# A change to a kernel

A Trainium2 kernel in raw Bass. Each change is traced through the code before it is run; then its result is given, and at the end why.

## The inputs

From the reference program:

~~~python
D_MODEL = 1024
BATCH = 1
SEQ = 256
DEPTH = 2
CHUNK = 64
Q_BLOCK = 128
EPS = 1e-6
ML_HEADS = 4
ML_HD = 256
ML_W = ML_HEADS * ML_HD
ML_CONV = 4
GLA_HEADS = 4
GLA_DK = 64
GLA_DV = 128
GLA_WK = GLA_HEADS * GLA_DK
GLA_W = GLA_HEADS * GLA_DV
GLA_RANK = 16
GLA_TAU = 16.0
DSA_HEADS = 4
DSA_HD = 128
DSA_W = DSA_HEADS * DSA_HD
IDX_HEADS = 8
IDX_DIM = 64
TOPK_MAX = 256
REL_BUCKETS = 32
REL_MAX_DIST = 128
D_MIX = ML_W + GLA_W + DSA_W
COLUMN_LAYOUT = (
    ('ml_q', ML_W), ('ml_k', ML_W), ('ml_v', ML_W), ('ml_o', ML_W), ('ml_z', ML_W),
    ('ml_i', ML_HEADS), ('ml_f', ML_HEADS),
    ('gla_q', GLA_WK), ('gla_k', GLA_WK), ('gla_v', GLA_W), ('gla_a', GLA_RANK), ('gla_r', GLA_W),
    ('dsa_q', DSA_W), ('dsa_k', DSA_W), ('dsa_v', DSA_W), ('dsa_z', DSA_W),
    ('idx_q', IDX_HEADS * IDX_DIM), ('idx_k', IDX_DIM), ('idx_w', IDX_HEADS),
)
N_IN = sum(width for _, width in COLUMN_LAYOUT)
DEPTH_2 = 1
D_FF = 2816
A_HEADS = 8
A_HEAD_DIM = 64
def setup_inputs(seed=0):
    out = dict(first_inputs(seed))
    for name, value in second_inputs(seed + 1).items():
        if name != "x":
            out[name + "_2"] = value
    return out
def setup_inputs(seed=0):
    import zlib
    import numpy as np
    out = dict(_drawn_inputs(seed))
    spreads = {}
    factors = {'ml_conv_b': 6.504,
     'ml_b_i': 64.0,
     'ml_norm_g': 4.247,
     'gla_b_a': 8.0,
     'gla_norm_g': 6.184,
     'dsa_q_g': 8.0,
     'dsa_k_g': 8.0,
     'rel_bias': 3.843,
     'ffn1_norm_2': 3.202,
     'mix_norm_2': 3.166,
     'gmlp_ln_g_2': 8.0,
     'gmlp_ln_b_2': 51.002,
     'gmlp_b_s_2': 4.285,
     'b_gate_2': 8.0,
     'ffn2_norm_2': 3.488}
    for name, (base, spread) in spreads.items():
        noise = np.random.default_rng([zlib.crc32(name.encode()), seed]).standard_normal(out[name].shape)
        drawn = base * np.exp(spread * noise) if base else spread * noise
        out[name] = jnp.asarray(drawn.astype(out[name].dtype))
    for name, factor in factors.items():
        out[name] = (out[name] * factor).astype(out[name].dtype)
    return out
~~~

## The kernel

This version passes the check below. Parts that the changes do not touch are left out, as marked.

~~~python
from contextlib import ExitStack
import numpy as np
import concourse.bass as bass
from concourse import mybir
F32 = mybir.dt.float32
F32R = mybir.dt.float32r
I32 = mybir.dt.int32
ALU = mybir.AluOpType
ACT = mybir.ActivationFunctionType
AX_X = mybir.AxisListType.X
P = 128
D = 1024
T = 256
KT = D // P
LAYERS = 2
EPS = 1e-6
RAW = 5
RING = 5
SLOT = 1024
R_IK, R_IQ, R_DQ, R_DK, R_GQ, R_GK, R_GV, R_DV = 1, 2, 6, 8, 10, 12, 14, 16
R_MQ, R_MV, R_DZ, R_GR, R_MO, R_MZ, R_END = 18, 34, 38, 42, 46, 54, 62
DQ_SLOT = 6
MQ_SLOT = 26
GATED = R_END - R_DZ
IN_SLOTS, OUT_SLOTS = 74, 16
EARLY, M_EARLY = 6, 8
# ... lines 27 to 29 left out
FFN_TILES = 2816 // P
FFN_SLOTS = 3 * FFN_TILES
MIX_IN_SLOTS, GATE_SLOTS, BRANCH_SLOTS, MIX_OUT_SLOTS = 20, 16, 8, 8
# ... lines 33 to 35 left out
MIX_OUT_AT = BRANCH_AT + BRANCH_SLOTS
FFN2_AT = MIX_OUT_AT + MIX_OUT_SLOTS
# ... lines 38 to 72 left out
C_ID, C_ONE, C_TRI = 0, P, 2 * P
# ... lines 74 to 78 left out
YS = 4
V_G, V_MG, V_GG, V_DQ, V_DK, V_GAINS = 0, 8, 16, 20, 21, 22
V_CW, V_CB, V_GB, V_BI, V_BF, V_WA = 22, 86, 102, 104, 105, 106
V_END = V_WA + 256
U_F1, U_MIX, U_F2, U_FIN, U_GAINS, U_B = 0, 8, 16, 24, 32, 32
U_END = U_B + 16
# ... lines 85 to 89 left out
N_UPDATES = 4
FINAL = LAYERS + 3
# ... lines 92 to 99 left out
def build(nc, d, out):
    ctx = ExitStack()
    with ctx:
# ... lines 103 to 107 left out
        ring = sb("ring", [P, RING, 2, SLOT], F32R)
# ... lines 109 to 112 left out
        gains2 = sb("gains2", [P, U_END])
# ... lines 114 to 117 left out
        ys = sb("ys", [P, YS, 2, T], F32R)
        var = sb("var", [P, 1024])
        rms = sb("rms", [P, 1024])
        iw = sb("iw", [P, 2, 8])
# ... lines 122 to 135 left out
        gs = sb("gs", [P, 3, 512])
# ... lines 137 to 146 left out
        wa = rden[:, :]
        tiny = sb("tiny", [P, 1])
        y = sb("y", [P, 16, T])
        xn = y[:, 0:8, :]
        rows = mq[:, 6, :]
        scaled = ex[:, 2:4, :]
        sqs = y[:, 8:16, :].rearrange("p a t -> p (a t)")
# ... lines 154 to 174 left out
        ps = [ctx.enter_context(nc.psum_tensor(f"ps{b}", [P, 512], F32)) for b in range(8)]
        var_ps, rms_ps = ps[7][:, 0:T], ps[7][:, T:2 * T]
# ... lines 177 to 183 left out
        bias_rows = nc.dram_tensor("bias_rows", [4, P, HOT], F32)
        ident = const[:, C_ID:C_ID + P]
        ones = const[:, C_ONE:C_ONE + P]
# ... lines 187 to 193 stand in the diff
        conv_out conv_e mqk_in ms mp mnum num_ev den den_sq hsq hssq hvar hrms
        sum_out x_new ffn_e ffn_h a_ps a_max a_e a_p a_T a_T_ev a_pv a_pv_ev
        at_done wT_in wT_cut ln_in ge_t ge_e ge_done ln_v ln_r vln sg sg_done mo_e merged stored""".split()
        S = {n: sem(n) for n in names}
# ... lines 198 to 200 left out
        def both(r):
            return r.rearrange("p (o t) -> p o t", o=1).broadcast_to((P, 2, T))
        block = ctx.enter_context(nc.Block())
        @block.sync
        def _(sp):
            def fetch(g, slot):
                p = g % LAYER_SLOTS
                if g < FFN1_AT and DQ_SLOT <= p < DQ_SLOT + 8:
                    first, q = slot - (p - DQ_SLOT) % 4, (p - DQ_SLOT) % 4
# ... lines 210 to 212 left out
                else:
                    sp.dma_start(raw[:, g % RAW, :], d["w"][slot]).then_inc(slot_in[g % RAW], 16)
            sp.dma_start(par[:, V_G:V_MG], d["par"][0][:, V_G:V_MG]).then_inc(S["g_in"], 16)
            fetch(0, 0)
            sp.dma_start(x[:, 4:KT, :], d["x"][:, 4:KT, :]).then_inc(x_in[1], 16)
            for g in range(1, RAW):
                fetch(g, g)
            sp.dma_start(const[:, C_LEV:], d["const"][:, C_LEV:]).then_inc(S["rest_in"], 16)
            sp.dma_start(par2[:], d["par2"]).then_inc(S["par2_in"], 16)
            def load_forget_weights(it):
                if it:
                    sp.wait_ge(S["gl_ps"], it)
                sp.dma_start(wa[64:80, :], d["par"][it][0:16, V_WA:V_END]).then_inc(S["wa_in"], 16)
            sp.wait_ge(S["pads"], 3)
# ... lines 227 to 235 left out
            def load_bias(it):
                sp.wait_ge(S["bias_out"], 16)
                sp.wait_ge(S["dvar"], it * 2 + 1)
                for u, (h0, nh, n, first) in enumerate(((0, 4, P, T - 1), (0, 2, T, P - 1), (2, 2, T, P - 1))):
                    src = bass.AP(bias_rows, h0 * P * HOT + first, [[HOT - 1, P], [P * HOT, nh], [1, n]])
                    sp.dma_start(biasm[:, u, :].rearrange("p (h n) -> p h n", h=nh), src)\
                        .then_inc(S["bias_in"], 16)
            for g in range(RAW, TOTAL_SLOTS):
                if g in (BIAS_AT, LAYER_SLOTS + BIAS_AT):
                    load_bias(g // LAYER_SLOTS)
                if g == LAYER_SLOTS:
# ... lines 247 to 259 stand in the diff
        def _(pool):
            step = Steps(pool, S["pool_steps"])
            def split(p, reg=0, per=0):
                g = p + RING
                if not on_vector(p):
                    pool.wait_ge(S["hi"], reg * per + (g + 1))
                    for a in range(0, SLOT, SLOT // 2):
                        part = slice(a, a + SLOT // 2)
                        last = pool.tensor_tensor(ring[:, g % RING, 1, part], raw[:, g % RAW, part],
                                                  ring[:, g % RING, 0, part].bitcast(F32), ALU.subtract)
# ... lines 270 to 275 left out
            pool.memset(wa[:], 0.0).then_inc(S["pads"], 1)
# ... lines 277 to 287 left out
            for it in range(LAYERS):
                def decay_mask(h):
                    pool.wait_ge(S["dec_e"], it * 4 + h + 1)
                    pool.tensor_tensor(dec[:, h, 0:P], dec[:, h, 0:P], tri, ALU.mult)
                    pool.tensor_tensor(dec[:, h, 2 * P:3 * P], dec[:, h, 2 * P:3 * P], tri,
                                       ALU.mult).then_inc(S["dec_m"], 1)
                def level_keys(lv):
# ... lines 295 to 298 left out
                    def first(ap):
# ... lines 300 to 317 left out
            def ffn(at):
                for p in range(at, at + FFN_SLOTS):
                    if p + RING < TOTAL_SLOTS:
                        split(p)
            ffn(FFN1_AT)
            pool.wait_ge(S["par2_in"], 16)
            wT = dec[:, :, :].rearrange("p a n -> p (a n)")[:, 0:1024].rearrange("p (g i) -> p g i", g=8)
            for p in range(MIX_AT, FFN2_AT):
                split(p)
                g = p - MIX_AT - 14
                if g == 0:
                    pool.wait_ge(S["wT_in"], 16)
# ... lines 330 to 338 stand in the diff
        def _(act):
            step = Steps(act, S["act_steps"])
            act.dma_start(x[:, 0:4, :], d["x"][:, 0:4, :]).then_inc(x_in[0], 16)
# ... lines 342 to 347 left out
            def inverse_root(n, v, r, ready, count, done):
                act.wait_ge(ready, count)
                step(act.activation(r, v, ACT.Ln))
                act.activation(r, r, ACT.Exp, scale=-0.5).then_inc(done, 1)
# ... lines 352 to 354 left out
            def split(p, reg=0, per=0):
                g = p + RING
                if p >= 0:
# ... lines 358 to 367 stand in the diff
                for k in ks:
                    if n is None:
                        act.wait_ge(x_in[k // 4], 16)
                    else:
                        act.wait_ge(S["x_new"], n * N_UPDATES + (k // 2 + 1))
                    act.activation(xs[:, k, 0, :], x[:, k, :], ACT.Identity, scale=g[:, col + k:col + k + 1])\
                        .then_inc(S["u_hi"], 1)
            def factor(n):
                inverse_root(n, var_ps, rms[:, 0:T], S["var0"], n + 1, S["rms0"])
            def norm(n, g, col, used):
                for k in range(KT):
                    act.wait_ge(S["x_f"], n * (KT // 2) + (k // 2 + 1))
                    if k < KT - 1:
                        act.wait_ge(S["xs_free"], n * (KT - 1) + (k + 1))
                    else:
                        act.wait_ge(S["slots_used"], used)
                    act.activation(xs[:, k, 0, :], xn_ps(k), ACT.Identity, scale=g[:, col + k:col + k + 1])\
                        .then_inc(S["x_hi"], 1)
# ... lines 386 to 395 left out
            for h in range(4):
                act.wait_ge(S["bias_ps"], h + 1)
                act.activation(relu4[:, h, :], ps[4 + h][:, 0:HOT], ACT.Copy, scale=-1.0).then_inc(S["bias_sb"], 1)
# ... lines 399 to 402 left out
            for it in range(LAYERS):
                act.wait_ge(S["par_in"], it * 16 + 16)
                def row_results():
                    act.wait_ge(S["early"], it * EARLY + 1)
# ... lines 407 to 412 left out
                def evacuate(r):
# ... lines 414 to 425 left out
                    elif r < R_MV:
# ... lines 427 to 429 left out
                        ins = act.activation(ca[:, m % 2, :], src[:, 0:T], ACT.Identity,
                                             scale=par[:, V_CW + 4 * m + 3:V_CW + 4 * m + 4],
# ... lines 432 to 437 left out
                    else:
                        m = r - R_DZ
                        if R_MO <= r < R_MZ:
                            dst = src[:, T:2 * T]
                        else:
                            dst = ex[:, m % 4, :]
                            if m >= 4:
                                act.wait_ge(S["gated"], it * GATED + m - 3)
                        ins = act.activation(dst, src[:, 0:T], ACT.Tanh, scale=0.5)
                    ins.then_inc(S["evac"], 1)
                def gate_softplus():
                    act.wait_ge(S["gatef"], it + 1)
                    step(act.activation(gate[0:4, G_E, :], gate[0:4, G_E, :], ACT.Exp, scale=-1.0))
                    act.activation(gate[0:4, G_E, :], gate[0:4, G_E, :], ACT.Ln, bias=1.0).then_inc(S["gateln"], 1)
# ... lines 452 to 454 left out
                        bank = ps[4 + 2 * (p % 2) + e]
                        act.activation(bank[:, 0:384], bank[:, 0:384], ACT.Relu).then_inc(S["idx_relu"], 1)
# ... lines 457 to 463 stand in the diff
                    act.wait_ge(S["gl_abs"], it + 1)
                    step(act.activation(gs[:, 1, :], gs[:, 1, :], ACT.Exp, scale=-1.0))
                    act.activation(gs[:, 1, :], gs[:, 1, :], ACT.Ln, bias=1.0).then_inc(S["gl_ln"], 1)
                def decay_top(h):
                    act.wait_ge(S["rows"], it * 4 + h + 1)
                    act.activation(emr[:, h, :], ps[6 + h % 2][:, T:2 * T], ACT.Exp, scale=-1.0).then_inc(S["emr_in"], 1)
                def decay(h):
                    act.wait_ge(S["dec_d"], it * 4 + h + 1)
                    act.activation(dec[:, h, :], dec[:, h, :], ACT.Exp, scale=-1.0).then_inc(S["dec_e"], 1)
                def level_exp(lv):
# ... lines 474 to 477 left out
                    dst = gs[:, 2, :].rearrange("p (m n) -> p m n", n=n)
# ... lines 479 to 482 left out
                def across():
                    act.wait_ge(S["lev_ps"], it * (LEVELS + 1) + LEVELS + 1)
                    for e in range(2):
                        act.activation(gax[:, e, :, :].rearrange("p a t -> p (a t)"), ps[6 + e][:, 0:T],
                                       ACT.Copy).then_inc(S["levx_ev"], 1)
                def dsa_square(w, tt):
                    if w:
                        act.wait_ge(S["evac"], it * R_END + R_DK + tt + 1)
# ... lines 491 to 498 left out
                def dsa_across(w, c):
                    act.wait_ge(S["tokT"], it * 4 + 2 * w + c + 1)
                    dst = dqk[:, 4 * w + 2 * c:4 * w + 2 * c + 2, :].rearrange("p a t -> p (a t)")
# ... lines 502 to 624 left out
            act.wait_ge(S["x_new"], (LAYERS + 1) * N_UPDATES)
# ... lines 626 to 628 left out
            def ffn(at, n, h_done, last):
                def gate_tanh(f):
                    act.wait_ge(S["ffn_t"], h_done + f + 1)
                    act.activation(ex[:, f % 2, :], ex[:, 2 + f % 2, :], ACT.Tanh, scale=0.5)\
                        .then_inc(S["ffn_e"], 1)
                def product_hi(f):
                    act.wait_ge(S["ffn_h"], h_done + f + 1)
                    act.activation(ys[:, f % YS, 0, :], ca[:, f % 2, :], ACT.Copy).then_inc(S["y_hi"], 1)
                def next_split(p):
                    if p + RING < TOTAL_SLOTS:
                        split(p)
                def tile(f):
                    p = at + 4 + 3 * (f - 2)
                    gate_tanh(f)
                    next_split(p)
                    product_hi(f)
                    next_split(p + 1)
                    if p + 2 < at + FFN_SLOTS - 2:
                        next_split(p + 2)
                log_and_exp()
                split(at)
                factor(n)
                act.preload_act_table(ACT.Tanh)
                split(at + 1)
                gate_tanh(0)
                gate_tanh(1)
                split(at + 2)
                product_hi(0)
                split(at + 3)
                product_hi(1)
                for f in range(2, FFN_TILES):
                    tile(f)
# ... lines 661 to 668 stand in the diff
            def m_evacuate(r):
                done = MIX_AT + (r + 1 if r < 8 else 12 if r < 10 else 16 if r < 12 else r + 5)
                act.wait_ge(S["slots_used"], done)
                src = ps[r % 4]
                if r < 10:
                    ins = act.activation(dv[:, r - 8, :], src[:, :], ACT.Copy)
                elif r < 12:
                    ins = act.activation(gv[:, r - 10, :], src[:, :], ACT.Copy)
                elif r < 16:
                    ins = act.activation(y[:, r - 12, :], src[:, 0:T], ACT.Copy)
                else:
                    c, dst = r - 16, mq if r < 24 else dqk
# ... lines 681 to 689 left out
            def turned(h):
# ... lines 691 to 693 left out
                act.activation(pml[:, h % 2, :], ps[7][:, 0:384], ACT.Copy).then_inc(S["a_T_ev"], 1)
# ... lines 695 to 698 left out
            def gelu_tanh(c):
                act.wait_ge(S["ge_t"], c + 1)
                act.activation(gs[:, c % 2, :], gs[:, c % 2, :], ACT.Tanh, scale=GELU_B).then_inc(S["ge_e"], 1)
            def branch_hi(k):
                if k < 4:
                    act.wait_ge(S["a_pv_ev"], k + 1)
                else:
                    act.wait_ge(S["sg_done"], k - 3)
                    act.wait_ge(S["xs_free"], (LAYERS + 1) * (KT - 1) + k - 3)
# ... lines 708 to 726 left out
            for r in range(M_EARLY):
                act.wait_ge(S["early"], LAYERS * EARLY + r + 1)
                act.sem_inc(S["evac"], 1)
# ... lines 730 to 738 left out
            def merged(n):
                act.wait_ge(S["merged"], n + 1)
                if n >= YS:
                    act.wait_ge(S["slots_used"], MIX_OUT_AT + n - YS + 1)
                act.activation(ys[:, n % YS, 0, :], mq[:, n, :], ACT.Copy).then_inc(S["y_hi"], 1)
# ... lines 744 to 746 left out
            for n in range(YS):
                merged(n)
            split(BRANCH_AT + KT - 1)
            for n in range(KT):
                if n < KT - 1:
                    split(MIX_OUT_AT + n)
                if n + YS < KT:
                    merged(n + YS)
            early(4, par2, U_F2)
            squares(4)
# ... lines 757 to 766 stand in the diff
            tt, ts, stt = dve.tensor_tensor, dve.tensor_scalar, dve.scalar_tensor_tensor
            def flat(ap):
                return ap.rearrange("p a t -> p (a t)")
            def refine(v, r):
                step(tt(v, v, r, ALU.mult))
                step(tt(v, v, r, ALU.mult))
                step(stt(r, v, -3.0, r, ALU.add, ALU.mult))
            def mean_square(dst, src, n, done):
                ts(dst, src, 1.0 / n, EPS, ALU.mult, ALU.add).then_inc(done, 1)
            def split(p, reg=0, per=0):
                g = p + RING
# ... lines 778 to 781 left out
            def early_lo(n, g, col, first=False, ks=range(KT)):
                for k in ks:
                    dve.wait_ge(S["u_hi"], n * KT + (k + 1))
                    if first and k % 2 == 0:
                        dve.wait_ge(x_in[k // 4], 16)
                        dve.sem_inc(S["x_new"], 1)
                    stt(xs[:, k, 1, :], x[:, k, :], g[:, col + k:col + k + 1], xs[:, k, 0, :].bitcast(F32),
                        ALU.mult, ALU.subtract).then_inc(S["u_lo"], 1)
            def add_squares(n):
                for b in range(1, 4):
                    dve.wait_ge(S["sq"], n * 4 + b + 1)
# ... lines 793 to 796 left out
                ins.then_inc(S["sq_sum"], 1)
            def factor(n, copy=False):
                dve.wait_ge(S["ssq"], n + 1)
                mean_square(var_ps, ps[4][:, 0:T], D, S["var0"])
                dve.wait_ge(S["rms0"], n + 1)
                v, r = var_ps, rms[:, 0:T]
                step(tt(v, v, r, ALU.mult))
                step(tt(v, v, r, ALU.mult))
                if copy:
                    stt(rms_ps, v, -3.0, r, ALU.add, ALU.mult)
                step(stt(r, v, -3.0, r, ALU.add, ALU.mult))
# ... lines 808 to 828 left out
            def update_x(n, slots, by):
                for b in range(4):
                    if b < 3:
                        dve.wait_ge(S["sum_out"], n * 3 + b + 1)
                    else:
                        dve.wait_ge(S["slots_used"], slots)
                    dst = flat(x[:, 2 * b:2 * b + 2, :])
                    ins = stt(dst, ps[4 + b][:, :], by, dst, ALU.mult, ALU.add)
                    ins.then_inc(S["x_new"], 1)
                dve.wait_ge(S["x_new"], n * N_UPDATES + 2 * N_UPDATES)
# ... lines 839 to 855 left out
            for it in range(LAYERS):
# ... lines 857 to 867 left out
                def gate_abs():
                    evacuated(0)
                    stt(gate[0:4, G_E, :], gate[0:4, G_F, :], -1.0, gate[0:4, G_F, :], ALU.mult, ALU.max).then_inc(S["gatef"], 1)
                def gate_scan():
                    dve.wait_ge(S["gateln"], it + 1)
                    step(stt(gate[0:4, G_LF, :], gate[0:4, G_F, :], 0.0, gate[0:4, G_E, :], ALU.min, ALU.subtract))
                    step(dve.tensor_tensor_scan(gate[0:4, G_CUM, :], gate[0:4, G_LF, :], gate[0:4, G_LF, :], 0.0,
                                                ALU.add, ALU.min))
                    tt(gate[0:4, G_A, :], gate[0:4, G_I, :], gate[0:4, G_CUM, :], ALU.subtract).then_inc(S["arow"], 1)
                    dve.wait_ge(S["arow"], it * 3 + 1)
                    dve.tensor_tensor_scan(gate[0:4, G_M, :], gate[0:4, G_A, :], gate[0:4, G_A, :], 0.0,
                                           ALU.max, ALU.max).then_inc(S["arow"], 1)
                    dve.wait_ge(S["arow"], it * 3 + 2)
                    tt(gate[0:4, G_FM, :], gate[0:4, G_CUM, :], gate[0:4, G_M, :], ALU.add).then_inc(S["arow"], 1)
                def gate_columns():
                    dve.wait_ge(S["gateT"], it + 1)
                    dve.tensor_copy(aT[:, :, :], ps[4][:, 384:392].rearrange("p (t h) -> p t h", t=2))\
                        .then_inc(S["gateT_ev"], 1)
# ... lines 886 to 892 stand in the diff
                    for e in range(2):
                        h = 2 * p + e
                        dve.wait_ge(S["idx_relu"], it * 8 + h + 1)
                        for k, (a, b) in enumerate(((0, P), (P, 3 * P))):
                            src, w = ps[4 + 2 * (p % 2) + e][:, a:b], iw[:, k, h:h + 1]
                            if h == 0:
                                ins = ts(score[:, a:b], src, w, None, ALU.mult)
                            else:
                                ins = stt(score[:, a:b], src, w, score[:, a:b], ALU.mult, ALU.add)
# ... lines 902 to 906 left out
                def forget_abs():
                    dve.wait_ge(S["gl_x"], it + 1)
                    stt(gs[:, 1, :], gs[:, 0, :], -1.0, gs[:, 0, :], ALU.mult, ALU.max).then_inc(S["gl_abs"], 1)
# ... lines 910 to 928 left out
                def decay(h):
                    dve.wait_ge(S["emr_in"], it * 4 + h + 1)
# ... lines 931 to 950 left out
                def level_distance(lv):
# ... lines 952 to 956 left out
                    here = cum_ps.rearrange("p c (m n) -> p c m n", n=n)
# ... lines 958 to 968 left out
                def level_take(lv):
# ... lines 970 to 975 left out
                    for e in range(2):
                        src = ps[6 + e][:, :].rearrange("p (a m n) -> p a m n", a=4, n=n)[:, :, :, half:]
                        dst = gat4[:, e, :, :].rearrange("p a (m n) -> p a m n", n=n)[:, :, :, half:]
# ... lines 979 to 1023 left out
                def convolve(m):
                    evacuated(R_MQ + m)
                    w = par[:, V_CW + 4 * m:V_CW + 4 * m + 4]
                    dst = ca[:, m % 2, :]
# ... lines 1028 to 1040 left out
                def conv_silu(m):
                    dve.wait_ge(S["conv_e"], it * 16 + m + 1)
                    dst = mq[:, m, :] if m < 8 else mk[:, m - 8, :]
# ... lines 1044 to 1148 left out
            def ffn(at, n, h_done, y_done, last):
# ... lines 1150 to 1153 left out
                def up(f, slot):
                    dve.wait_ge(S["slots_used"], slot + 1)
                    stt(ca[:, f % 2, :], ps[2 * (f % 2) + 1][:, 0:T], -0.5, rms[:, 0:T], ALU.mult, ALU.mult)\
                        .then_inc(S["ffn_u"], 1)
                def up_gate(f):
                    dve.wait_ge(S["ffn_u"], h_done + f + 1)
                    step(tt(ca[:, f % 2, :], ca[:, f % 2, :], ex[:, 2 + f % 2, :], ALU.mult))
                def product(f):
                    dve.wait_ge(S["ffn_e"], h_done + f + 1)
# ... lines 1163 to 1190 left out
                product(1)
                product_lo(1)
                split(at + 2)
# ... lines 1194 to 1201 stand in the diff
                        split(p)
            ffn(FFN1_AT, 2, 0, LAYERS * OUT_SLOTS, False)
            def softmax(h):
                dve.wait_ge(S["a_ps"], h + 1)
                L = lg[:, h % 2, 0:384]
                step(stt(L, ps[4 + h % 2][:, 0:384], -1.0, const[:, C_CAUS:C_CAUS + 384], ALU.mult, ALU.subtract))
# ... lines 1208 to 1217 left out
            def gelu_in(c):
                dve.wait_ge(S["evac"], LAYERS * R_END + (12 if c < 2 else 16))
# ... lines 1220 to 1251 left out
            def spatial(pr):
# ... lines 1253 to 1255 left out
                dst = ps[4 + pr][:, T:2 * T]
# ... lines 1257 to 1293 left out
            dve.wait_ge(S["evac"], LAYERS * R_END + 32)
            y_done = LAYERS * OUT_SLOTS + FFN_TILES
            def merge(n):
# ... lines 1297 to 1300 left out
                tt(mq[:, n, :], a, dqk[:, n, :], ALU.add).then_inc(S["merged"], 1)
            for n in range(KT):
                if n == KT - 1:
                    for i in range(YS):
                        split_y(mq[:, i, :], i % YS, y_done + i + 1)
                split(BRANCH_AT + n)
                merge(n)
            for n in range(KT):
                if n < KT - 1:
                    split(MIX_OUT_AT + n)
                if n + YS < KT:
                    split_y(mq[:, n + YS, :], n % YS, y_done + n + YS + 1)
            update_x(3, FFN2_AT, 0.5)
            early_lo(4, par2, U_F2)
# ... lines 1315 to 1326 stand in the diff
            def sum_squares(n):
                if n == 0:
                    pe.wait_ge(S["bias_sb"], 1)
                    pe.wait_ge(S["const_in"], 16)
                pe.wait_ge(S["sq_sum"], n + 1)
                for c in range(2):
                    last = mm(ps[4][:, 0:T], ones, sqs[:, c * T:(c + 1) * T], start=(c == 0), stop=(c == 1))
                last.then_inc(S["ssq"], 1)
            PARTS = ((0, 0), (0, 1), (1, 0))
            def tile_product(bank, half, slot, rhs, ks=range(KT), at=0, ready=None, freed=False, first=True, final=True):
# ... lines 1337 to 1339 left out
                for i, (k, wp, xp) in enumerate(order):
# ... lines 1341 to 1345 left out
                    if freed and (wp, xp) == PARTS[-1] and k < KT - 1:
                        last.then_inc(S["xs_free"], 1)
                return last
            def around_squares(bank, slot, n):
                tile_product(bank, 0, slot, xs_part, range(KT // 2), final=False)
                sum_squares(n)
                tile_product(bank, 0, slot, xs_part, range(KT // 2, KT), first=False).then_inc(S["slots_used"], 1)
# ... lines 1353 to 1369 left out
            def first_two(a, b, rhs, ready):
                def part(bank, slot, k, wp, xp, start=False, stop=False):
                    return mm(ps[bank][:, 0:T], ring[:, slot % RING, wp, k * P:(k + 1) * P], rhs(k, xp),
                              start=start, stop=stop)
# ... lines 1374 to 1397 left out
            def sum_slot(slot, at, first, last_one):
                for n in range(KT):
                    for j, (wp, xp) in enumerate(PARTS):
                        ins = mm(ps[4 + n // 2][:, n % 2 * T:(n % 2 + 1) * T],
                                 ring[:, slot % RING, wp, n * P:(n + 1) * P], ys[:, at, xp, :],
                                 start=(first and n % 2 == 0 and j == 0), stop=(last_one and j == 2),
                                 skip_group_check=True)
                    if last_one and n % 2 and n < KT - 1:
                        ins.then_inc(S["sum_out"], 1)
                ins.then_inc(S["slots_used"], 1)
            def early_ready(n):
                def ready(k, part):
                    if part == 0:
                        pe.wait_ge(S["u_hi"], n * KT + (k + 1))
                    else:
                        pe.wait_ge(S["u_lo"], n * KT + (k + 1))
                return ready
            def norm_ready(n):
                def ready(k, part):
                    if part == 0:
                        pe.wait_ge(S["x_hi"], n * KT + (k + 1))
                    else:
                        pe.wait_ge(S["x_lo"], n * KT + (k + 1))
# ... lines 1421 to 1434 left out
            for it in range(LAYERS):
# ... lines 1436 to 1439 left out
                def bank_free(r):
# ... lines 1441 to 1444 left out
                    elif r - 4 >= EARLY:
                        evacuated(r - 4)
                    elif r >= 4:
                        pe.wait_ge(S["early"], it * EARLY + r - 4 + 1)
# ... lines 1449 to 1456 stand in the diff
                    pe.wait_ge(S["arow"], it * 3 + 1)
                    pe.wait_ge(S["idx_used"], it * 4 + 1)
                    for tt in range(2):
                        last = mm(ps[4][:, 384 + 4 * tt:388 + 4 * tt], gate[0:4, G_A, tt * P:(tt + 1) * P],
                                  ident[0:4, 0:4], start=True, stop=True)
                    last.then_inc(S["gateT"], 1)
                def spread_rows(h):
                    if h == 0:
                        pe.wait_ge(S["gateT_ev"], it + 1)
# ... lines 1466 to 1468 left out
                    elif h > 1:
                        pe.wait_ge(S["emr_in"], it * 4 + h - 1)
                        pe.wait_ge(S["dec_d"], it * 4 + h - 1)
                    mm(ps[6 + h % 2][:, :], pick[:, h, :], rows_r, start=True, stop=True).then_inc(S["rows"], 1)
# ... lines 1473 to 1480 stand in the diff
                    else:
                        pe.wait_ge(S["idx_used"], it * 4 + p - 1)
                    two = ps[4 + 2 * (p % 2)], ps[5 + 2 * (p % 2)]
                    halves = [slice(64 * e, 64 * e + 64) for e in range(2)]
                    for e, rows in enumerate(halves):
                        mm(two[e][:, 0:P], iq[rows, p, 0:P], ik[rows, 0:P], start=True, stop=True)
                    for e, rows in enumerate(halves):
                        mm(two[e][:, P:3 * P], iq[rows, p, P:T], ik[rows, :],
# ... lines 1489 to 1496 stand in the diff
                        pe.wait_ge(S["k_scaled"], it + 1)
                    else:
# ... lines 1499 to 1509 left out
                def level(lv):
# ... lines 1511 to 1514 left out
                    else:
                        evacuated(R_GK + 1)
                        pe.wait_ge(S["gl_x"], it + 1)
                        pe.wait_ge(S["dec_d"], it * 4 + 4)
                        pe.wait_ge(S["emr_in"], it * 4 + 4)
                    for tt in range(2) if lv < LEVELS else (0,):
                        for pr in range(2):
# ... lines 1522 to 1527 left out
                            for e in range(2):
                                rows = slice(64 * e, 64 * e + 64)
# ... lines 1530 to 1550 left out
                def dsa_logits(u):
# ... lines 1552 to 1557 left out
                    heads, n, ts = (range(4), P, slice(0, P)) if u == 0 else \
# ... lines 1559 to 1614 left out
                def ml_squares(g):
# ... lines 1616 to 1618 left out
                    sq = mq[:, 4 * g:4 * g + 4, :].rearrange("p (h c) t -> p h c t", h=2)
# ... lines 1620 to 1637 left out
                for p in range(IN_SLOTS):
                    done = results_at(p)
                    if p in VALUE_SLOTS:
                        r, q = VALUE_SLOTS[p]
# ... lines 1642 to 1647 stand in the diff
                            pe.wait_ge(S["x_lo"], it * KT + 2 * q + 2)
                        value_slot((r % 4, (r + 1) % 4), p, q, r < R_GQ)
                    else:
# ... lines 1651 to 1654 left out
                        elif r > 1:
# ... lines 1656 to 1659 left out
                            tile_product(r % 4, 0, p, xs_part, freed=(r == EARLY - 1)).then_inc(S["slots_used"], 1)
# ... lines 1661 to 1672 left out
                for i in range(OUT_SLOTS):
                    arrived(IN_SLOTS + i)
                    pe.wait_ge(S["y_lo"], it * OUT_SLOTS + (i + 1))
# ... lines 1676 to 1682 stand in the diff
                here(at + 2)
                around_squares(2, at + 2, n)
                here(at + 3)
                tile_product(3, 0, at + 3, xs_part).then_inc(S["slots_used"], 1)
                for f in range(2, FFN_TILES):
                    slot = at + 4 + 3 * (f - 2)
                    if f == 2:
                        pe.wait_ge(S["ffn_t"], h_done + 1)
                    else:
                        pe.wait_ge(S["y_lo"], y_done + f - 1)
                    here(slot)
                    tile_product(2 * (f % 2), 0, slot, xs_part).then_inc(S["slots_used"], 1)
                    here(slot + 1)
                    if f == 2:
                        pe.wait_ge(S["ffn_u"], h_done + 1)
                    tile_product(2 * (f % 2) + 1, 0, slot + 1, xs_part).then_inc(S["slots_used"], 1)
# ... lines 1699 to 1705 stand in the diff
                    pe.wait_ge(S["y_lo"], y_done + f + 1)
                    sum_slot(slot, f % YS, False, f == FFN_TILES - 1)
            ffn(FFN1_AT, 2, 0, LAYERS * OUT_SLOTS)
            def m_evac(r):
                pe.wait_ge(S["evac"], LAYERS * R_END + r + 1)
            def scores2(h):
                rows = slice(64 * (h % 2), 64 * (h % 2) + 64)
# ... lines 1713 to 1765 left out
            for p in range(MIX_IN_SLOTS + GATE_SLOTS):
                slot = MIX_AT + p
                if 8 <= p < 16:
# ... lines 1769 to 1773 left out
                    if r == M_EARLY:
                        pe.wait_ge(S["x_hi"], LAYERS * KT + 2 * q + 2)
                        pe.wait_ge(S["x_lo"], LAYERS * KT + 2 * q + 2)
# ... lines 1777 to 1793 left out
            for n in range(KT):
# ... lines 1795 to 1800 left out
                for g in range(2):
                    last = tile_product(n % 4, g, slot, lambda k, part: branch(4 * g + k, part), range(4), at=4 * g,
                                        ready=(lambda k, part: pe.wait_ge(
                                            S["b_lo" if part else "b_hi"], 4 * g + k + 1)) if n == 0 else None)
                    if n == KT - 1 and g == 0:
                        last.then_inc(S["at_done"], 1)
                last.then_inc(S["slots_used"], 1)
            for k in range(KT):
# ... lines 1809 to 1821 stand in the diff
    large = exact + (np.log(np.maximum(n, 1).astype(np.float32) / np.float32(exact))
                     / np.float32(np.log(128 / exact)) * np.float32(half - exact)).astype(np.int32)
    return np.where(rel > 0, half, 0) + np.where(n < exact, n, np.minimum(large, half - 1))
# ... lines 1825 to 1848 left out
def layer_weights(w, wo):
# ... lines 1850 to 1852 left out
    c, at = {}, 0
# ... lines 1854 to 1856 left out
    rows = np.zeros((D, P), np.float32)
# ... lines 1858 to 1868 left out
def kernel(**a):
# ... lines 1870 to 1880 left out
    both = in_tiles(np.concatenate([a["w_branch_attn_2"][0], a["w_branch_gmlp_2"][0]], 0))
# ... lines 1882 to 1916 left out
~~~

## The check

Each version is built for the chip and then run in the instruction-level simulator with its race detector on. The run must end, and the outputs must be finite and agree with the reference within bounds. A version can fail by a data race, a semaphore race, a deadlock, NaN or inf, wrong values, a read of memory that it has not written, or a refusal by the build. The simulator fills memory that was never written with NaN and refuses most reads of bytes that still belong to an earlier tile.

## Change 1, to the kernel above

~~~diff
--- before.py
+++ after.py
@@ -187,7 +187,7 @@
         tri = const[:, C_TRI:C_TRI + P]
         names = """g_in const_in par_in par2_in rb_in bias_ps bias_sb bias_out bias_in pads hi y_hi y_lo x_f x_hi b_hi b_lo rest_in tap
         dve_steps act_steps pool_steps slots_used evac gated
-        sq ssq var0 rms0 u_hi u_lo early xs_free sq_sum rms_last last_f x_g ffn_t ffn_u x_lo gatef gateln arow gateT gateT_ev iwT iwT_ev rows dec_d dec_e dec_m emr_in
+        sq ssq var0 rms0 end_out end_x end_sq end_fold end_var end_rms end_r end_ps end_xg end_sb u_hi u_lo early xs_free sq_sum last_f ffn_t ffn_u x_lo gatef gateln arow gateT gateT_ev iwT iwT_ev rows dec_d dec_e dec_m emr_in
         gl_ps gl_x gl_abs gl_ln gl_cum lev_d lev_e lev_q lev_k lev_ps lev_ev levx_ev
         gout gout_ev gsq gssq gvar grms idx_ps idx_relu idx_used pen
         dsq dvar drms k_scaled q_fac tokT dqk_in rows_hi rows_lo bias_r pick_in wa_in dl_ps dl dl_max dl_e dl_p dT dT_ev dpv dpv_ev
@@ -247,13 +247,11 @@
                     load_forget_weights(1)
                 sp.wait_ge(lo[g % RAW], g // RAW)
                 fetch(g, stored_at(g))
-            for k in range(0, KT, 2):
-                if k < KT - 2:
+            for k in (0, 2, 6, 4):
+                if k == 6:
+                    sp.wait_ge(S["last_f"], 1)
+                else:
                     sp.wait_ge(S["x_f"], FINAL_AT + k // 2 + 1)
-                    if k == KT - 4:
-                        sp.wait_ge(S["last_f"], 1)
-                else:
-                    sp.wait_ge(S["last_f"], 2)
                 sp.dma_start(out[:, k:k + 2, :], xn[:, k:k + 2, :]).then_inc(S["stored"], 16)
             sp.wait_ge(S["stored"], 16 * (KT // 2))
         @block.gpsimd
@@ -330,9 +328,8 @@
                 if 0 <= g < 8:
                     pool.tensor_tensor(wT[:, g, :], wT[:, g, :], tri, ALU.mult).then_inc(S["wT_cut"], 1)
             ffn(FFN2_AT)
-            pool.wait_ge(S["x_g"], 3)
-            pool.wait_ge(S["rms_last"], 1)
-            pool.tensor_tensor(xn[:, KT - 3, :], xn[:, KT - 3, :], rms[:, 0:T], ALU.mult).then_inc(S["last_f"], 1)
+            pool.wait_ge(S["end_xg"], 8)
+            pool.wait_ge(S["end_sb"], 1)
             pool.tensor_tensor(xn[:, KT - 2:KT, :], xn[:, KT - 2:KT, :], both(rms[:, 0:T]), ALU.mult)\
                 .then_inc(S["last_f"], 1)
         @block.scalar
@@ -358,10 +355,10 @@
                     act.wait_ge(S["slots_used"], reg * per + (p + 1))
                 act.wait_ge(slot_in[g % RAW], reg * (16 * per // RAW) + 16 * (g // RAW + 1))
                 act.activation(ring[:, g % RING, 0, :], raw[:, g % RAW, :], ACT.Copy).then_inc(S["hi"], 1)
-            def squares(n, last=False):
+            def squares(n):
                 for b in range(4):
                     act.wait_ge(S["x_new"], n * N_UPDATES + (b + 1))
-                    act.activation(ps[3][:, :] if b == 0 and not last else sqs[:, b * 512:(b + 1) * 512],
+                    act.activation(ps[3][:, :] if b == 0 else sqs[:, b * 512:(b + 1) * 512],
                                    x[:, 2 * b:2 * b + 2, :].rearrange("p a t -> p (a t)"), ACT.Square)\
                         .then_inc(S["sq"], 1)
             def early(n, g, col, ks=range(KT)):
@@ -457,7 +454,7 @@
                 def forget_gate():
                     act.wait_ge(S["gl_ps"], it + 1)
                     for c in range(2):
-                        ins = act.activation(gs[:, 0, c * T:(c + 1) * T], ps[5][:, c * T:(c + 1) * T],
+                        ins = act.activation(gs[:, 0, c * T:(c + 1) * T], ps[1][:, c * T:(c + 1) * T],
                                              ACT.Identity, bias=par[:, V_GB + c:V_GB + c + 1])
                     ins.then_inc(S["gl_x"], 1)
                 def forget_softplus():
@@ -661,8 +658,7 @@
                 if not last:
                     act.wait_ge(S["par2_in"], 16)
                     early(n + 1, par2, U_MIX)
-                squares(n + 1, last)
-                if not last:
+                    squares(n + 1)
                     for p in range(at + FFN_SLOTS - 2, at + FFN_SLOTS):
                         split(p)
             ffn(FFN1_AT, 2, 0, False)
@@ -757,10 +753,29 @@
             split(FFN2_AT - 1)
             ffn(FFN2_AT, 4, FFN_TILES, True)
             log_and_exp()
-            for k in range(KT - 3, KT):
+            def end_square(a, b):
+                act.wait_ge(S["end_x"], a // 2 + 1 if b - a == 2 else a - 2)
+                act.activation(sqs[:, a * T:b * T], x[:, a:b, :].rearrange("p a t -> p (a t)"), ACT.Square)\
+                    .then_inc(S["end_sq"], 1)
+            def end_gain(k):
                 act.activation(xn[:, k, :], x[:, k, :], ACT.Identity, scale=gains2[:, U_FIN + k:U_FIN + k + 1])\
-                    .then_inc(S["x_g"], 1)
-            factor(FINAL)
+                    .then_inc(S["end_xg"], 1)
+            end_square(0, 2)
+            end_square(2, 4)
+            for k in range(3):
+                end_gain(k)
+            end_square(4, 6)
+            end_square(6, 7)
+            end_square(7, 8)
+            for k in range(3, 5):
+                end_gain(k)
+            act.wait_ge(S["end_var"], 1)
+            step(act.activation(rms[:, 512:514], var[:, 0:2], ACT.Ln))
+            act.activation(rms[:, 512:514], rms[:, 512:514], ACT.Exp, scale=-0.5).then_inc(S["end_rms"], 1)
+            for k in range(5, 8):
+                end_gain(k)
+            act.wait_ge(S["end_ps"], 2)
+            act.activation(rms[:, 0:T], ps[6][:, 0:T], ACT.Copy).then_inc(S["end_sb"], 1)
         @block.vector
         def _(dve):
             step = Steps(dve, S["dve_steps"])
@@ -886,7 +901,7 @@
                     dve.wait_ge(S["gateT_ev"], it + 1)
                 def index_columns():
                     dve.wait_ge(S["iwT"], it + 1)
-                    ts(iw[:, :, :], ps[4][:, 0:16].rearrange("p (t h) -> p t h", t=2), 8.0 ** -0.5, None,
+                    ts(iw[:, :, :], ps[0][:, 0:16].rearrange("p (t h) -> p t h", t=2), 8.0 ** -0.5, None,
                        ALU.mult).then_inc(S["iwT_ev"], 1)
                     dve.wait_ge(S["iwT_ev"], it + 1)
                 def index_sum(p):
@@ -1194,8 +1209,8 @@
                 split(at + 3)
                 for f in range(2, FFN_TILES):
                     tile(f)
-                update_x(n, at + FFN_SLOTS, 0.25)
                 if not last:
+                    update_x(n, at + FFN_SLOTS, 0.25)
                     early_lo(n + 1, par2, U_MIX)
                     add_squares(n + 1)
                     for p in range(at + FFN_SLOTS - 2, at + FFN_SLOTS):
@@ -1315,12 +1330,34 @@
             add_squares(4)
             split(FFN2_AT - 1)
             ffn(FFN2_AT, 4, FFN_TILES, y_done + KT, True)
-            factor(FINAL, True)
-            dve.sem_inc(S["rms_last"], 1)
-            for k in range(KT - 3):
-                ins = stt(xn[:, k, :], x[:, k, :], gains2[:, U_FIN + k:U_FIN + k + 1], rms_ps, ALU.mult, ALU.mult)
-                if k % 2 or k == KT - 4:
-                    ins.then_inc(S["x_f"], 1)
+            def end_update(a, b):
+                dve.wait_ge(S["end_out"], a // 2 + 1)
+                dst = flat(x[:, a:b, :])
+                stt(dst, ps[4 + a // 2][:, a % 2 * T:a % 2 * T + (b - a) * T], 0.25, dst, ALU.mult, ALU.add)\
+                    .then_inc(S["end_x"], 1)
+            def end_fold(a, b, n, squares_done):
+                dve.wait_ge(S["end_sq"], squares_done)
+                return tt(sqs[:, a * T:(a + n) * T], sqs[:, a * T:(a + n) * T], sqs[:, b * T:(b + n) * T], ALU.add)
+            end_update(0, 2)
+            end_update(2, 4)
+            end_fold(0, 2, 2, 2).then_inc(S["end_fold"], 1)
+            end_update(4, 6)
+            dve.wait_ge(S["end_fold"], 1)
+            end_fold(0, 1, 1, 2).then_inc(S["end_fold"], 1)
+            end_fold(4, 5, 1, 3).then_inc(S["end_fold"], 1)
+            end_update(6, 7)
+            end_update(7, 8)
+            dve.wait_ge(S["ssq"], FINAL + 1)
+            mean_square(var[:, 0:2], ps[4][:, 0:2], D, S["end_var"])
+            dve.wait_ge(S["end_rms"], 1)
+            v, r = var[:, 0:2], rms[:, 512:514]
+            step(tt(v, v, r, ALU.mult))
+            step(tt(v, v, r, ALU.mult))
+            stt(r, v, -3.0, r, ALU.add, ALU.mult).then_inc(S["end_r"], 1)
+            dve.wait_ge(S["end_ps"], 1)
+            for k in range(0, KT - 2, 2):
+                dve.wait_ge(S["end_xg"], k + 2)
+                tt(xn[:, k:k + 2, :], xn[:, k:k + 2, :], both(ps[5][:, 0:T]), ALU.mult).then_inc(S["x_f"], 1)
         @block.tensor
         def _(pe):
             mm = pe.matmul
@@ -1449,8 +1486,9 @@
                 def index_columns():
                     evacuated(0)
                     pe.wait_ge(S["rest_in"], 16)
+                    pe.wait_ge(S["early"], it * EARLY + 5)
                     for tt in range(2):
-                        last = mm(ps[4][:, 8 * tt:8 * tt + 8], rows[:, tt * P:(tt + 1) * P], ident[:, 96:104],
+                        last = mm(ps[0][:, 8 * tt:8 * tt + 8], rows[:, tt * P:(tt + 1) * P], ident[:, 96:104],
                                   start=True, stop=True)
                     last.then_inc(S["iwT"], 1)
                 def gate_columns():
@@ -1473,8 +1511,8 @@
                 def index_logits(p):
                     evacuated(R_IQ + 3)
                     if p == 0:
-                        pe.wait_ge(S["iwT_ev"], it + 1)
-                        pe.wait_ge(S["gl_x"], it + 1)
+                        pe.wait_ge(S["x_hi"], it * KT + 4)
+                        pe.wait_ge(S["x_lo"], it * KT + 4)
                     elif p == 1:
                         pe.wait_ge(S["x_hi"], (it + 1) * KT)
                         pe.wait_ge(S["x_lo"], (it + 1) * KT)
@@ -1489,8 +1527,9 @@
                            start=True, stop=True).then_inc(S["idx_ps"], 1)
                 def forget_gate():
                     pe.wait_ge(S["wa_in"], 16 * it + 16)
+                    pe.wait_ge(S["early"], it * EARLY + 6)
                     for c in range(2):
-                        last = mm(ps[5][:, c * T:(c + 1) * T], wa[:, c * P:(c + 1) * P], rows, start=True, stop=True)
+                        last = mm(ps[1][:, c * T:(c + 1) * T], wa[:, c * P:(c + 1) * P], rows, start=True, stop=True)
                     last.then_inc(S["gl_ps"], 1)
                 def dsa_across(w, c):
                     if w:
@@ -1642,6 +1681,9 @@
                         if q == 0:
                             bank_free(r)
                             bank_free(r + 1)
+                        if q == 0 and r == R_DK:
+                            pe.wait_ge(S["iwT_ev"], it + 1)
+                            pe.wait_ge(S["gl_x"], it + 1)
                         arrived(p)
                         if r == EARLY:
                             pe.wait_ge(S["x_hi"], it * KT + 2 * q + 2)
@@ -1676,7 +1718,30 @@
                     sum_slot(IN_SLOTS + i, i % YS, i == 0, i == OUT_SLOTS - 1)
             def here(n):
                 pe.wait_ge(lo[n % RAW], n // RAW + 1)
-            def ffn(at, n, h_done, y_done):
+            def end_sums(slot, y_done):
+                first = FFN_TILES - 3
+                def part(n, tiles):
+                    for i in tiles:
+                        for j, (wp, xp) in enumerate(PARTS):
+                            ins = mm(ps[4 + n // 2][:, n % 2 * T:(n % 2 + 1) * T],
+                                     ring[:, (slot + i) % RING, wp, n * P:(n + 1) * P], ys[:, (first + i) % YS, xp, :],
+                                     start=False, stop=(i == 2 and j == 2), skip_group_check=True)
+                    return ins
+                here(slot + 1)
+                pe.wait_ge(S["y_lo"], y_done + first + 2)
+                for n in range(4):
+                    part(n, (0, 1))
+                here(slot + 2)
+                pe.wait_ge(S["y_lo"], y_done + first + 3)
+                for n in range(4):
+                    ins = part(n, (2,))
+                    if n % 2:
+                        ins.then_inc(S["end_out"], 1)
+                part(4, (0, 1, 2))
+                part(5, (0, 1, 2)).then_inc(S["end_out"], 1)
+                part(6, (0, 1, 2))
+                part(7, (0, 1, 2)).then_inc(S["end_out"], 1)
+            def ffn(at, n, h_done, y_done, last=False):
                 here(at)
                 here(at + 1)
                 first_two((0, at), (1, at + 1), xs_part, early_ready(n))
@@ -1699,7 +1764,11 @@
                     here(slot + 2)
                     if f == 2:
                         pe.wait_ge(S["y_lo"], y_done + 1)
-                    sum_slot(slot + 2, (f - 2) % YS, f == 2, False)
+                    if not last or f < FFN_TILES - 1:
+                        sum_slot(slot + 2, (f - 2) % YS, f == 2, False)
+                if last:
+                    end_sums(at + FFN_SLOTS - 3, y_done)
+                    return
                 for f in range(FFN_TILES - 2, FFN_TILES):
                     slot = at + FFN_SLOTS - FFN_TILES + f
                     here(slot)
@@ -1809,13 +1878,25 @@
                 here(MIX_OUT_AT + k)
                 pe.wait_ge(S["y_lo"], LAYERS * OUT_SLOTS + FFN_TILES + k + 1)
                 sum_slot(MIX_OUT_AT + k, k % YS, k == 0, k == KT - 1)
-            ffn(FFN2_AT, 4, FFN_TILES, LAYERS * OUT_SLOTS + FFN_TILES + KT)
-            for b in range(N_UPDATES):
-                pe.wait_ge(S["sq"], FINAL * N_UPDATES + b + 1)
-                for a in range(2):
-                    last = mm(ps[4][:, 0:T], ones, sqs[:, (2 * b + a) * T:(2 * b + a + 1) * T],
-                              start=(b == 0 and a == 0), stop=(b == N_UPDATES - 1 and a == 1))
-            last.then_inc(S["ssq"], 1)
+            ffn(FFN2_AT, 4, FFN_TILES, LAYERS * OUT_SLOTS + FFN_TILES + KT, True)
+            def end_squares(k, first=False, final=False):
+                for c in range(2):
+                    last = mm(ps[4][:, c:c + 1], sqs[:, k * T + c * P:k * T + (c + 1) * P], ones[:, 0:1],
+                              start=(first and c == 0), stop=(final and c == 1), skip_group_check=True)
+                return last
+            pe.wait_ge(S["end_fold"], 3)
+            end_squares(0, first=True)
+            end_squares(4)
+            pe.wait_ge(S["end_sq"], 4)
+            end_squares(6)
+            pe.wait_ge(S["end_sq"], 5)
+            end_squares(7, final=True).then_inc(S["ssq"], 1)
+            pe.wait_ge(S["end_r"], 1)
+            for b in (5, 6):
+                for c in range(2):
+                    last = mm(ps[b][:, c * P:(c + 1) * P], rms[:, 512 + c:513 + c].broadcast_to((P, P)), ident,
+                              start=True, stop=True)
+                last.then_inc(S["end_ps"], 1)
 def bucket(rel):
     half, exact = 16, 8
     n = np.abs(rel)
~~~

### Trace

1. Hunks in diff order.
- Names: adds `end_*`, drops `rms_last`, `x_g`.
- Sync tail: stores in order 0, 2, 6, 4; pair 6 waits `last_f` 1, the others `x_f`.
- Pool tail: waits `end_xg` 8, `end_sb` 1; one multiply on `xn[:, 6:8]`.
- ACT `squares` loses `last`.
- ACT `forget_gate` reads `ps[1]`, not `ps[5]`.
- ACT `ffn`: `squares(n + 1)` only if not last.
- ACT tail: `end_square`, `end_gain`, Ln/Exp on `var[:, 0:2]` into `rms[:, 512:514]`, copy of `ps[6]` into `rms[:, 0:T]`.
- DVE `index_columns` reads `ps[0]`.
- DVE `ffn`: `update_x` only if not last.
- DVE tail: `end_update`, `end_fold`, refinement, multiplies by `ps[5]`.
- PE `index_columns` writes `ps[0]`, waits `early` 5.
- PE `index_logits(0)` swaps `iwT_ev`, `gl_x` for `x_hi`, `x_lo` 4.
- PE `forget_gate` writes `ps[1]`, waits `early` 6.
- PE slot loop: `iwT_ev`, `gl_x` waits at `r == R_DK`.
- PE `end_sums`, `ffn(..., last)`, `end_squares`, broadcast matmuls into `ps[5]`, `ps[6]`.

2. `end_sums` indices. FFN_TILES = 22, FFN_SLOTS = 66. In the loop, f = 21 gives slot = at+61, so slot+2 = at+63 holds tile 19, with `here(at+63)` still waited and its `sum_slot` skipped. `end_sums(at+63)` has first = 19. The pairs are (at+63, tile 19), (at+64, tile 20), (at+65, tile 21), as in the old tail `at + 44 + f`. The `ys` slots are 3, 0, 1. The waits `y_lo` at y_done+21 and +22 cover tiles 20 and 21, and the first also covers 19. Each n receives all three tiles once. `start=False` continues the groups opened at f = 2, where only even n carries `start`. Arithmetic is unchanged.

3. Do the dropped `slots_used` increments starve a wait? Slots at+63 to at+65 no longer increment. In the last FFN `split(p)` runs only when `p + RING < TOTAL_SLOTS`, so p is at most at+60. `up(21)` waits at+63, reached by slot at+62. The wait at `at + FFN_SLOTS` left with `update_x`. The ring slots of at+63..65 were last used by at+58..60, all counted. The body of `product_lo` and part of DVE `tile` are left out.

4. PSUM banks in `end_sums`. `end_out` counts: 1 after n = 1 (bank 4), 2 after n = 3 (bank 5), 3 after n = 5 (bank 6), 4 after n = 7 (bank 7). `end_update` waits `a // 2 + 1`: 1, 2, 3, 4, 4 for a = 0, 2, 4, 6, 7. Each bank is complete before DVE reads it, and the PE then writes only higher banks. The Trainium skill (PSUM — Partial Sum Buffer) states that matmuls complete in program order, so the increments on the last matmul cover the earlier ones. Column ranges: a = 6 reads 0:256, a = 7 reads 256:512 of bank 7.

5. `end_square` waits. (0,2): 1; (2,4): 2; (4,6): 3; (6,7): `a - 2` = 4; (7,8): 5. These match the five `end_x` increments in DVE order. `end_gain(0..2)` follows the wait for 2, gains 3..4 and 5..7 follow the wait for 5, so every `x` read is covered. `sqs` is `y[:, 8:16]` and `xn` is `y[:, 0:8]`; they do not overlap. Earlier readers of those bytes precede the FFN matmuls that feed `end_out`.

6. Folds. The first fold adds blocks 2,3 onto 0,1 after `end_sq` 2. The second reads blocks 0 and 1, written by the first on the same engine; `dve.wait_ge(S["end_fold"], 1)` orders it. The third adds 5 onto 4 after `end_sq` 3, untouched by the others. Blocks 0, 4, 6, 7 then hold all eight squares. ACT writes 6 and 7 while DVE works in 0..5. `end_fold` reaches 3 only by all three increments.

7. `end_squares` into `ps[4][:, c:c+1]`. Does it collide with `end_update(0, 2)` reading bank 4? `end_fold` 3 depends on `end_sq`, which depends on `end_x` 1, that read's completion. The output is [128 tokens, 1], lhsT an fp32 SBUF slice, rhs `ones[:, 0:1]`. Only the first matmul has `start`; it clears the bank's bits, so column 1's first write overwrites and later ones add. That is the disjoint-column idiom. `ssq` counts: `sum_squares(n)` for n = 0..4 gives 5, and this increment gives FINAL+1 = 6.

8. Root chain. `mean_square` writes `var[:, 0:2]` and increments `end_var`; ACT takes Ln under `step`, then Exp with `end_rms`. DVE steps twice and writes r = (v·r² − 3)·r, about −2/rms, the same quantity the old `rms_ps` held, so `gains2` keeps its convention. Both columns of `rms[:, 512:514]` are written before any read. `end_r` rides on the last `stt`.

9. Broadcast matmul. `out[m, n]` sums `r[k]·ident[k, n]`, giving r of token c·128+n on every partition. Both c use `start=True` in one bank; bits are cleared, data stays, nothing accumulates. Bank 5's read (`end_x` 2) and bank 6's read (`end_x` 3) lie upstream of `end_sq` 5, so the writes are ordered. The stationary operand has a free step of 0. On whether TensorE or the builder accepts that, the Trainium skill does not say; it stays open.

10. Output. DVE reads `ps[5]` after `end_ps` 1 while the PE writes bank 6; ACT reads `ps[6]` after `end_ps` 2. The DVE multiply has one PSUM input. `end_xg` waits 2, 4, 6 give `x_f` FINAL_AT+1..3, waited by stores 0, 2, 4. Pool touches SBUF only and needs `end_xg` 8 and `end_sb`. ACT's overwrite of `rms[:, 0:T]` follows `up(21)` through `y_lo` and `end_out`. The cross-engine order has no cycle: ACT reaches `end_sq` 2 and 3 needing only `end_x` 2 and 3, which DVE issues earlier.

11. Layer banks. Results use bank r % 4. `early` 5 and 6 free result 4 (bank 0) and result 5 (bank 1). The next users are r = 8 = R_DK and 9, where the new waits on `iwT_ev` and `gl_x` stand inside the value-slot branch; `r < R_GQ` in `value_slot` shows R_DQ and R_DK pass there. This holds if both functions are issued before that slot and the DVE and ACT readers do not stand behind its results. The schedule lists are left out.

12. `index_logits(0)` writes banks 4 and 5. The waits it lost guarded the moved readers. `x_hi`/`x_lo` at 4 cover k = 0..3, half of what p = 1 waits for banks 6 and 7, which fits `xn_ps(k)` lying two per bank; `xn_ps` is left out. `factor` reads `ps[4][:, 0:T]` before `x_f`, hence before `x_hi`. `evacuated(R_IQ + 3)` remains. `gate_columns` keeps its `idx_used` wait for bank 4.

13. Weighing. No printed line yields a certain fault. Open points are the zero-step stationary operand (a build refusal, met first if real) and the unseen placement of the moved layer work (race or deadlock). The riskiest new access is the reuse of `ps[0]` and `ps[1]`, closed by the `early` waits before and `if q == 0 and r == R_DK:` after. The forecast is a pass.

Verdict before the run: it passes the check (chance of passing: 62 in 100).

### Result

The version passed the check. It also gave the right result on a Trainium2 chip.

## Why change 1 passed

A near version failed with a data race:

~~~text
PsumBankConflict: PSUM bank conflict (core 0): DVE READ(ps5) and the earlier Activation READ(ps5) both use PSUM bank 5, partitions 0-31, and nothing orders them: the earlier instruction is Activation instruction #1020 and engine DVE is only synchronized with Activation instructions through #1016.
Prior Instruction I-4441 : ACT Activation wait:S[end_ps]>=1 out=[dt.float32@rms_set:[[1024, 128], [1, 256]]] in=[dt.float32@ps5_set:[[512, 128], [1, 256]], 0, 1, 0] func=ActivationFunctionType.Copy  update:S[end_sb]++1
[cut]
~~~

From that version to this one:

~~~diff
--- before.py
+++ after.py
@@ -775,6 +775,6 @@
             for k in range(5, 8):
                 end_gain(k)
-            act.wait_ge(S["end_ps"], 1)
-            act.activation(rms[:, 0:T], ps[5][:, 0:T], ACT.Copy).then_inc(S["end_sb"], 1)
+            act.wait_ge(S["end_ps"], 2)
+            act.activation(rms[:, 0:T], ps[6][:, 0:T], ACT.Copy).then_inc(S["end_sb"], 1)
         @block.vector
         def _(dve):
@@ -1893,8 +1893,9 @@
             end_squares(7, final=True).then_inc(S["ssq"], 1)
             pe.wait_ge(S["end_r"], 1)
-            for c in range(2):
-                last = mm(ps[5][:, c * P:(c + 1) * P], rms[:, 512 + c:513 + c].broadcast_to((P, P)), ident,
-                          start=True, stop=True)
-            last.then_inc(S["end_ps"], 1)
+            for b in (5, 6):
+                for c in range(2):
+                    last = mm(ps[b][:, c * P:(c + 1) * P], rms[:, 512 + c:513 + c].broadcast_to((P, P)), ident,
+                              start=True, stop=True)
+                last.then_inc(S["end_ps"], 1)
 def bucket(rel):
     half, exact = 16, 8
~~~

The tightest place is the tail, where the final scale is broadcast into PSUM and two engines then read it. DVE reads `both(ps[5][:, 0:T])` after `end_ps` 1, and ACT copies the same scale into `rms[:, 0:T]` for Pool. No wait orders these two readers against each other. The loop `for b in (5, 6):` writes the broadcast twice, and ACT reads `ps[6][:, 0:T]` after `act.wait_ge(S["end_ps"], 2)`. Each engine has its own bank, and each read follows that bank's last matmul.

The deciding rule comes from the Trainium skill (PSUM — Partial Sum Buffer): two engines on the same bank and quadrant at once collide, reads against reads included, and colliding readers mostly get wrong data. The message agrees with it.

In the near version both readers waited for `end_ps` 1 and both read bank 5; DVE's further waits on `end_xg` cover only gains that ACT issues before its copy. The message names I-4441, the ACT Copy with `wait:S[end_ps]>=1` from `ps5_set`, against a DVE READ(ps5). That read is likely the `tt` on `both(ps[5][:, 0:T])`; its text is cut. The kernel before the change had no such pair: DVE read `rms_ps` alone and Pool read `rms` in SBUF after `rms_last`.

The trace in hindsight. Step 10 decided it: DVE on `ps[5]` after `end_ps` 1, ACT on `ps[6]` after `end_ps` 2. It gave the bank split without stating that read against read collides. Steps 4, 5 and 7 recount correctly. Step 13 ranked the reuse of `ps[0]` and `ps[1]` as riskiest; the near version broke on the tail banks. The build and the chip run settle the zero-step stationary operand of step 9. Steps 3, 11 and 12 rested on left-out lines (`product_lo`, the schedule lists, `xn_ps`), step 12 on an inferred two-per-bank layout; the simulator raised no race or deadlock there.

To carry over. When a change lets ScalarE and VectorE both read one matmul result in PSUM, check that they read different banks or quadrants or that a semaphore orders them; a shared wait on the producer does not order two readers.
